# A change to a kernel

A Trainium2 kernel in raw Bass. Each change is traced through the code before it is run; then its result is given, and at the end why.

## The inputs

From the reference program:

~~~python
D_MODEL = 1024
BATCH = 1
SEQ = 256
DEPTH = 2
CHUNK = 64
HEAD_DIM = 64
ROPE_THETA = 10000.0
EPS = 1e-6
A_Q_HEADS = (D_MODEL // 2) // HEAD_DIM
A_KV_HEADS = A_Q_HEADS // 4
A_WINDOW = 128
A_PREV_CHUNKS = A_WINDOW // CHUNK
B_KEY_DIM = 128
B_VAL_DIM = 128
B_HEADS = (D_MODEL // 2) // B_VAL_DIM
B_BLOCK = 32
C_HEADS = D_MODEL // HEAD_DIM
C_PREV_CHUNKS = 8
REL_CLIP = 128
D_FF = 2816
CONV_WIDTH = 3
A_Q_DIM = A_Q_HEADS * HEAD_DIM
A_KV_DIM = A_KV_HEADS * HEAD_DIM
B_QK_DIM = B_HEADS * B_KEY_DIM
B_V_DIM = B_HEADS * B_VAL_DIM
EVEN_IN = A_Q_DIM + 2 * A_KV_DIM + 2 * B_QK_DIM + 2 * B_V_DIM
EVEN_MIX = A_Q_DIM + B_V_DIM
EVEN_SPLITS = (A_Q_DIM,
               A_Q_DIM + A_KV_DIM,
               A_Q_DIM + 2 * A_KV_DIM,
               A_Q_DIM + 2 * A_KV_DIM + B_QK_DIM,
               A_Q_DIM + 2 * A_KV_DIM + 2 * B_QK_DIM,
               A_Q_DIM + 2 * A_KV_DIM + 2 * B_QK_DIM + B_V_DIM)
C_DIM = C_HEADS * HEAD_DIM
ODD_IN = 3 * C_DIM
DEPTH_2 = 1
def setup_inputs(seed=0):
    out = dict(first_inputs(seed))
    for name, value in second_inputs(seed + 1).items():
        if name != "x":
            out[name + "_2"] = value
    return out
def setup_inputs(seed=0):
    import zlib
    import numpy as np
    out = dict(_drawn_inputs(seed))
    spreads = {}
    factors = {'even_sinks': 8.0,
     'hgrn_norm_w': 2.735,
     'ffn_conv_b': 3.299,
     'g_mix_2': 3.317,
     'b_forget_2': 40.728,
     'g_q_moba_2': 8.0,
     'g_k_moba_2': 8.0,
     'g_q_fox_2': 8.0,
     'g_k_fox_2': 8.0,
     'g_q_mem_2': 8.0,
     'g_k_mem_2': 8.0,
     'g_mem_2': 8.0,
     'g_ffn_2': 4.08}
    for name, (base, spread) in spreads.items():
        noise = np.random.default_rng([zlib.crc32(name.encode()), seed]).standard_normal(out[name].shape)
        drawn = base * np.exp(spread * noise) if base else spread * noise
        out[name] = jnp.asarray(drawn.astype(out[name].dtype))
    for name, factor in factors.items():
        out[name] = (out[name] * factor).astype(out[name].dtype)
    return out
~~~

## The kernel

This version passes the check below. Parts that the changes do not touch are left out, as marked.

~~~python
from contextlib import ExitStack
import numpy as np
import concourse.bass as bass
from concourse import mybir
F32 = mybir.dt.float32
F32R = mybir.dt.float32r
U32 = mybir.dt.uint32
ALU = mybir.AluOpType
ACT = mybir.ActivationFunctionType
AX = mybir.AxisListType
P = 128
S = 256
NT = S // P
# ... lines 14 to 17 left out
HD = 64
# ... lines 19 to 21 left out
BLK = 32
# ... lines 23 to 27 left out
STREAM = [
# ... lines 29 to 31 left out
    ("odd_v", 8, 1, 1024), ("odd_qk", 16, 8, 128), ("odd_out", 8, 1, 1024),
# ... lines 33 to 37 left out
FIRST, COUNT, WIDTH, NK, COLS = {}, {}, [], {}, {}
for _name, _n, _k, _c in STREAM:
    FIRST[_name], COUNT[_name], NK[_name], COLS[_name] = len(WIDTH), _n, _k, _c
# ... lines 41 to 47 left out
DIST = {"up0": (1, 0), "up1": (1, 0), "up2": (1, 0), "odd_qk": (7, 1), "odd_out": (7, 1), "lead1": (7, 1),
# ... lines 49 to 51 left out
def ring():
# ... lines 53 to 56 left out
    for n in range(UNITS):
        both, last_owner = [], -1
        for i, size in enumerate((HI_RING, LO_RING)):
            if n < last("fill") + FEW:
                size -= kept
            elif n == last("fill") + FEW:
# ... lines 63 to 160 left out
def build(nc, dram, out):
    with ExitStack() as ctx:
# ... lines 163 to 165 left out
        def sem(name):
            sems[name] = ctx.enter_context(nc.semaphore(name))
            return sems[name]
# ... lines 169 to 181 left out
        pr = sb("pr", [2, 512])
# ... lines 183 to 204 left out
        tot = sb("tot", [20, 2])
        rec = sb("rec", [20, 2])
        snk, esnk = top[:, 8:16, :], tot[:, 8:16, :]
# ... lines 208 to 254 left out
        ps = ctx.enter_context(nc.psum_tensor("ps", [P, 8, 512], F32))
# ... lines 256 to 277 left out
        out_in, half_made = sem("out_in"), sem("half_made")
        hi_done, lo_done = sem("hi_done"), sem("lo_done")
        unit_used = sem("unit_used")
        tile_done = sem("tile_done")
        set_up = sem("set_up")
        scaled_ms, summed_ms, rooted = sem("scaled_ms"), sem("summed_ms"), sem("rooted")
        squared, weighed, normed, resid = sem("squared"), sem("weighed"), sem("normed"), sem("resid")
        turned, y_hi_done, y_lo_done = sem("turned"), sem("y_hi_done"), sem("y_lo_done")
        head_sq, head_sum, head_ms, head_root = sem("head_sq"), sem("head_sum"), sem("head_ms"), sem("head_root")
# ... lines 287 to 293 stand in the diff
        low_part, summed = sem("low_part"), sem("summed")
        hmul, h_hi_done, h_lo_done = sem("hmul"), sem("h_hi_done"), sem("h_lo_done")
        fill_evac, hg_evac, affine, key_made = sem("fill_evac"), sem("hg_evac"), sem("affine"), sem("key_made")
        mk_ready, mk_turned, mk_evac = sem("mk_ready"), sem("mk_turned"), sem("mk_evac")
        dve_sink, act_sink = sem("dve_sink"), sem("act_sink")
        roped, a_turned, a_evac = sem("roped"), sem("a_turned"), sem("a_evac")
        lb_sub, lb_sig, lb_done = sem("lb_sub"), sem("lb_sig"), sem("lb_done")
        qf_evac, f_done, ln_done, cum_done = sem("qf_evac"), sem("f_done"), sem("ln_done"), sem("cum_done")
        exp_done, last_done, exp3_done, dec_done = sem("exp_done"), sem("last_done"), sem("exp3_done"), sem("dec_done")
# ... lines 303 to 305 left out
        q_evac, k_evac, v_evac = (sem(x) for x in ("q_evac", "k_evac", "v_evac"))
# ... lines 307 to 312 left out
        br_hi, br_lo, br_used = sem("br_hi"), sem("br_lo"), sem("br_used")
        br_sum, merged_hi, merged_lo = sem("br_sum"), sem("merged_hi"), sem("merged_lo")
        block = ctx.enter_context(nc.Block())
        ATT = {"a": (0, 8, HD), "c": (8, 16, HD), "m": (24, 8, HD), "f": (32, 8, HD), "x": (40, 4, P)}
        COLUMN = {"a": 0, "c": 0, "m": 0, "f": 8, "x": 16}
        def third_heads(k):
            n = 2 * k
            return [("m", n), ("m", n + 1)] if n < 8 else [("f", n - 8), ("f", n - 7)] if n < 16 else [("x", n - 16), ("x", n - 15)]
# ... lines 321 to 325 left out
        junk = [sc, pr]
# ... lines 327 to 348 left out
        def scaled_count(a):
            return a + 1 - ATT["c"][0]
# ... lines 351 to 365 left out
        def _(sp):
# ... lines 367 to 370 left out
            def bias_load(hh):
                if hh < 4:
                    sp.wait_ge(unit_used, last("down0"))
                else:
                    sp.wait_ge(row_max, ATT["c"][0] + hh - 3)
                sp.dma_start(bias[:, hh % 4, :], dram["rel"][hh]).then_inc(bias_in[hh % 4], 16)
            BIAS_AT = {last("down0") + RAW + 1: range(4)}
            for j in range(1, 7):
                BIAS_AT[FIRST["odd_qk"] + 2 * j + RAW + 2] = (2 * j + 2, 2 * j + 3)
# ... lines 380 to 392 left out
            GAIN_AT = {FIRST["fill"] + 4: (2, 3), FIRST["up0"] + 10: (4, 5), FIRST["odd_qk"] + 4: (6, 7), FIRST["up1"] + 10: (8, 9),
# ... lines 394 to 423 left out
        def _(pool):
# ... lines 425 to 438 left out
            def head_roots(i, nh, d):
                pool.wait_ge(head_sum, i + 1)
                pool.tensor_scalar(hm[:, i % 2, :nh], hs[:, i % 2, :nh], 1.0 / d, EPS, ALU.mult, ALU.add).then_inc(head_ms, 1)
# ... lines 442 to 455 left out
            for t in range(NT):
                pool.wait_ge(mem_in[t], 16)
                for c in range(2):
                    cols = slice(512 * c, 512 * c + 512)
                    pool.tensor_tensor(xhat[:, t, cols], mem_x[:, t, cols], gain[:, 1, cols], ALU.mult).then_inc(weighed, 1)
# ... lines 461 to 464 left out
            pool.tensor_tensor(whole(hd), whole(hk), whole(hd), ALU.mult).then_inc(dec_done, 1)
            pool.tensor_tensor(whole(hq), whole(hq), whole(he), ALU.mult).then_inc(dec_done, 1)
            pool.wait_ge(const_in, 16 * 8)
            pool.wait_ge(hg_evac, 1)
            for t in range(NT):
                pool.tensor_tensor(hg[:, t, :], hg[:, t, :], hw[:, :], ALU.mult).then_inc(gated, 1)
# ... lines 471 to 485 left out
        def _(act):
            done = [0]
            def round_unit(n):
                w = WIDTH[n]
                act.wait_ge(raw_in[n % RAW], 16 * (n // RAW + 1))
                act.activation(hi_at(n)[:, :w], raw_at(n)[:, :w], ACT.Copy).then_inc(hi_done, 1)
            def units(upto):
                while done[0] < upto:
                    round_unit(done[0])
                    done[0] += 1
            def square(g, t, halves, waits):
                for i in range(2):
# ... lines 498 to 500 left out
                    act.activation(junk[t][:, i, :], halves[i], ACT.Square, scale=D ** -0.5,
# ... lines 502 to 508 left out
            def turned_hi(stage, base, dst, tiles=(0, 1)):
                for t in tiles:
                    for kh in range(2):
                        act.wait_ge(turned, turns_before(stage) + 2 * t + kh + 1)
                        act.activation(token_half(dst, kh, t), split4(bank(base + 2 * t + kh)), ACT.Copy).then_inc(y_hi_done, 1)
# ... lines 514 to 526 left out
                    act.wait_ge(head_sum, i - 1)
                act.activation(head_junk(i)[:, :nh * d].rearrange("p (a b) -> p a b", a=nh), src, ACT.Square).then_inc(head_sq, 1)
            def exps(stage, hh):
                a, col = ATT[stage][0] + hh, COLUMN[stage] + hh
                act.wait_ge(maxed, a + 1)
                if a >= 2:
                    act.wait_ge(probs_turned, a - 1)
                for t in range(NT):
                    c = slice(256 * t, 256 * t + 256) if stage == "x" else slice(P * t, P + 256 * t)
# ... lines 536 to 541 stand in the diff
                def copy(j):
                    act.wait_ge(hmul, J0 + j + 1)
                    act.activation(h_hi[:, j, :], pt[:, j % 2, :S], ACT.Copy).then_inc(h_hi_done, 1)
                act.wait_ge(lead_made, 2 * layer + 1)
                act.activation(xhat[:, 0, 0:512], bank(2 if layer == 1 else 0), ACT.Copy).then_inc(lead_copied, 1)
                act.wait_ge(lead_made, 2 * layer + 2)
                act.activation(xhat[:, 0, 512:768], lead_place(layer, 2, 0), ACT.Copy).then_inc(lead_copied, 1)
                units(up + 10)
                act.wait_ge(unit_used, up + 4)
                act.activation(xhat[:, 1, 0:512], bank(0 if layer == 1 else 2), ACT.Copy).then_inc(lead_copied, 1)
                for j in range(KF):
                    if j < LEADS:
                        act.wait_ge(lead_turned, LEADS * layer + j + 1)
                    else:
                        act.wait_ge(unit_used, up + 2 * j + 2)
                        act.activation(pr[:, j % 2, :].rearrange("p (a b) -> p a b", a=2), both_parts(j, 1), ACT.Copy).then_inc(low_part, 1)
# ... lines 558 to 560 left out
                    g = up_place(j, 0) if j < LEADS else pr[:, j % 2, 0:S]
                    if layer < 2:
                        act.activation(sc[:, j % 2, :S], g, ACT.Identity, scale=conv[:, layer, j, 2:3],
# ... lines 564 to 577 left out
                if layer == 0:
                    for t in range(NT):
                        act.wait_ge(mk_turned, t + 1)
                        act.activation(mk_t[:, :, t * P:(t + 1) * P], split4(bank(2 + t)), ACT.Copy).then_inc(mk_evac, 1)
                units(last(f"down{layer}"))
            def input_hi(t, kh):
                act.wait_ge(input_weighed, 2 * t + kh + 1)
                act.activation(token_half(y_hi, kh, t), split4(pt[:, kh, :]), ACT.Copy).then_inc(y_hi_done, 1)
# ... lines 586 to 598 left out
            for t in range(NT):
                act.wait_ge(rooted, norm_count(1, t))
                for c in range(2):
                    act.wait_ge(weighed, half_count(1, t, c))
                    cols = slice(512 * c, 512 * c + 512)
                    act.activation(xhat[:, t, cols], xhat[:, t, cols], ACT.Copy, scale=rstd[:, 1, t:t + 1]).then_inc(normed, 1)
# ... lines 605 to 614 left out
            act.activation(whole(hk), whole(hf), ACT.Copy, scale=-1.0, bias=1.0).then_inc(key_made, 1)
# ... lines 616 to 619 left out
            act.activation(hq[:, 0:2, :].rearrange("p a b -> p (a b)"), bank(2), ACT.Copy).then_inc(qf_evac, 1)
            act.wait_ge(cum_done, 1)
            act.activation(whole(he), whole(hc), ACT.Exp).then_inc(exp_done, 1)
            act.activation(whole(hd), whole(hc), ACT.Exp, scale=-1.0).then_inc(exp_done, 1)
# ... lines 624 to 627 left out
            act.activation(hq[:, 2:4, :].rearrange("p a b -> p (a b)"), bank(3), ACT.Copy).then_inc(qf_evac, 1)
            units(last("even_i"))
            for b in range(2):
                act.wait_ge(a_turned, b + 1)
                act.activation(q_t[:, :, b * P:(b + 1) * P], split4(bank(b)), ACT.Copy, scale=HD ** -0.5).then_inc(a_evac, 1)
            act.wait_ge(a_turned, 3)
            act.activation(k_t[:, :], ps[:, 6, :S], ACT.Copy).then_inc(a_evac, 1)
            units(FIRST["fill"] + 2)
            for t in range(NT):
                act.wait_ge(kend_turned, t + 1)
                act.activation(kend[:, t, :], bank(7 - t), ACT.Copy).then_inc(kend_evac, 1)
            def fill_copy(p):
                act.wait_ge(unit_used, FIRST["fill"] + 2 * p + 2)
                dst = (hg, mk, mv)[p // 2][:, :, 256 * (p % 2):256 * (p % 2) + 256]
                act.activation(dst, bank(6).rearrange("p (t c) -> p t c", t=NT), ACT.Copy).then_inc(fill_evac, 1)
            def even_hi(kh, t, i):
                act.wait_ge(turned, 4 * 2 + i)
                act.activation(token_half(y_hi, kh, t), split4(bank(EVEN_TURN[kh][t])), ACT.Copy).then_inc(y_hi_done, 1)
# ... lines 646 to 672 left out
            def out_hi(e):
                act.wait_ge(mixed, ATT["c"][0] + 4 * e + 4)
                act.activation(y2_hi[:, 2 * e:2 * e + 2, :], mixed_bank(2 * e), ACT.Copy).then_inc(y_hi_done, 1)
            units(last("odd_v") + 4)
            act.wait_ge(unit_used, last("odd_v"))
            act.activation(v1[:, 0, :], two_banks(4), ACT.Copy).then_inc(v_evac, 1)
            act.activation(warm[:, :], half[:, 8:16], ACT.Exp)
            for j in range(9):
                if j < 8:
                    act.wait_ge(unit_used, FIRST["odd_qk"] + 2 * j + 1)
                    act.activation(q1_t[:, j, :], qk_place(j, 0), ACT.Copy, scale=HD ** -0.5).then_inc(q_evac, 1)
                units(FIRST["odd_qk"] + 2 * j + 6)
# ... lines 685 to 692 stand in the diff
            norms_between(6, 2, (6, 0), "odd_out", 6, 4)
            feed_forward(1)
            norms_between(8, 3, (4, 6), "down1", 7, 0)
            units(last("moba_qk") + 2)
            act.wait_ge(unit_used, last("moba_qk"))
            act.activation(qkm[:, 0, :], two_banks(4), ACT.Copy).then_inc(m_evac, 1)
            units(last("moba_qk") + 4)
            act.wait_ge(m_evac, 2)
            for t in range(NT):
# ... lines 702 to 704 left out
            act.activation(v2[:, 0, :], two_banks(0), ACT.Copy).then_inc(v2_evac, 1)
            units(last("fox_qk") + 2)
            act.wait_ge(unit_used, last("fox_qk"))
            act.activation(qkf[:, 0, :], two_banks(4), ACT.Copy).then_inc(f_evac, 1)
# ... lines 709 to 715 left out
            for t in range(NT):
                act.activation(qc[:, t, :], bank(2 * t), ACT.Copy).then_inc(c_evac, 1)
# ... lines 718 to 722 left out
            def gate_copy(u):
                act.wait_ge(unit_used, FIRST["gates"] + 2 * u + 2)
                act.activation(gate[:, 2 * u:2 * u + 2, :].rearrange("p a b -> p (a b)"), bank(6 + u % 2), ACT.Copy).then_inc(gate_evac, 1)
            def heads_copy(first, n, dst, q_tiles, base):
                for b in range(n):
                    kh, t = b % 2, b // 2
                    act.wait_ge(heads_turned, first + b + 1)
                    act.activation(token_half(dst, kh, t), split4(bank(base + b)), ACT.Copy,
                                   scale=HD ** -0.5 if kh == 0 else 1.0).then_inc(heads_evac, 1)
            def branch_hi(i):
                act.wait_ge(mixed, (28, 32, 36, 40, 42, 44)[i])
                act.activation(branch_y(0, i // 2)[:, 2 * (i % 2):2 * (i % 2) + 2, :], mixed_bank(2 * i), ACT.Copy).then_inc(br_hi, 1)
# ... lines 735 to 739 left out
            for k in range(10):
                units(FIRST["gates"] + 2 * k + 8)
                for stage, hh in third_heads(k):
                    exps(stage, hh)
                if k == 0:
                    for t in range(NT):
                        act.wait_ge(heads_turned, 8 + t + 1)
                        act.activation(qc_t[:, :, t * P:(t + 1) * P], split4(bank(4 + t)), ACT.Copy, scale=P ** -0.5).then_inc(heads_evac, 1)
                if k == 1:
                    act.wait_ge(forget, 1)
                    act.activation(fz[:, 2, :], fz[:, 1, :], ACT.Exp, scale=-1.0).then_inc(forget_e, 1)
                    act.wait_ge(forget_e, 1)
# ... lines 752 to 759 stand in the diff
            act.wait_ge(gate_evac, 12)
            for b in range(3):
                units(FIRST["branches"] + 2 * b + 4)
                g = gate[:, 8 * b:8 * b + 8, :].rearrange("p a b -> p (a b)")
                act.activation(g, g, ACT.Sigmoid).then_inc(gate_sig, 1)
                if b == 0:
                    branch_hi(5)
            units(FIRST["merge_out"] + 4)
            for c in range(2):
                act.wait_ge(br_sum, 2 + c + 1)
                act.activation(h_hi[:, 4 * c:4 * c + 4, :], m_sum[:, 4 * c:4 * c + 4, :], ACT.Copy).then_inc(merged_hi, 1)
# ... lines 771 to 780 left out
        def _(pe):
            def wait_unit(n):
                pe.wait_ge(lo_done, n + 1)
            def tokens_unit(name, n, t, base, y, splits, lo_last=False, y_lo_at=None):
                yh, yl = y
                k, tok = n - FIRST[name], slice(t * P, (t + 1) * P)
                for i, (x, w) in enumerate(((yh, hi_at), (yl, hi_at), (yh, lo_at)) if lo_last else ((yh, hi_at), (yh, lo_at), (yl, hi_at))):
                    if i == 2 and lo_last:
                        wait_unit(n)
                    if i == 2 and y_lo_at is not None:
                        pe.wait_ge(y_lo_done, y_lo_at)
# ... lines 792 to 802 left out
            def tokens_by(name, base, y, splits=((0, 512), (512, 512)), entry=None, stage=None, before_last=lambda: None, needs=None, turn_next=lambda: None):
# ... lines 804 to 806 left out
                def by_tile(first, count, leads, is_tail):
                    for n in range(first, first + count):
# ... lines 809 to 815 left out
                        if leads and n == n0 + 4:
                            pe.wait_ge(y_lo_done, 4 * stage + 2)
# ... lines 818 to 834 left out
                if stage is not None and lead:
                    by_tile(n, lead, True, False)
                    n += lead
                    pe.wait_ge(y_lo_done, 4 * stage + 4)
# ... lines 839 to 850 left out
            def features_of(n, outs, y, nk=KD, cols=P, stage=None):
                pe.wait_ge(lo_done, n + 1)
                yh, yl = y
                for f, dst in enumerate(outs):
                    for k in range(nk):
                        if stage is not None and k % 4 == 0:
                            pe.wait_ge(y_lo_done, 4 * stage + 3 + k // 4)
                        at = slice(k * cols + f * P, k * cols + (f + 1) * P)
# ... lines 859 to 861 left out
            def features_pair(n, dst):
                pe.wait_ge(lo_done, n + 1)
                for k in range(KD):
                    at = slice(k * P, (k + 1) * P)
# ... lines 866 to 877 left out
            def enter(stage, base, name, out_base, ready=normed, counts=None, y=None, turned_first=False, **more):
# ... lines 879 to 882 left out
                pe.wait_ge(y_lo_done, 4 * stage + 1)
# ... lines 884 to 891 left out
            def operands(stage, hh):
                if stage == "a":
                    g, p = hh // 4, hh % 4
                    r = slice(64 * g, 64 * g + 64)
# ... lines 896 to 898 left out
                r = slice(64 * (hh % 2), 64 * (hh % 2) + 64)
# ... lines 900 to 906 left out
            def scores(stage, hh):
                a = ATT[stage][0] + hh
# ... lines 909 to 911 left out
                for t in range(NT):
# ... lines 913 to 916 left out
                    if stage == "f":
                        r = slice(64 * (hh % 2), 64 * (hh % 2) + 64)
                        mm = pe.matmul(dst, pick[r, hh, :], ncum[r, :n], start=False, stop=True)
                mm.then_inc(scored, 1)
            def turn_probs(stage, hh):
                a = ATT[stage][0] + hh
                if stage == "a":
                    pe.wait_ge(powed, a + 1)
                else:
                    pe.wait_ge(probs_scaled, scaled_count(a))
                if a >= 2:
                    pe.wait_ge(probs_copied, a - 1)
                for i in range(4 if stage == "x" else 3):
                    to = (0, 2, 1, 3)[i] if stage == "x" else i
                    mm = pe.transpose(ps[:, 2 + a % 2, to * P:(to + 1) * P], pr[:, a % 2, i * P:(i + 1) * P], ident[:, :])
                mm.then_inc(probs_turned, 1)
# ... lines 933 to 941 left out
            def mix_pair(stage, p):
                a = ATT[stage][0] + 2 * p
                pe.wait_ge(probs_copied, a + 2)
                dst = mixed_bank(p)[:, p % 2, :]
                for kt in range(NT):
                    for i in range(2):
                        _, _, v = operands(stage, 2 * p + i)
                        mm = pe.matmul(dst[HD * i:HD * i + HD, kt * P:S], v(kt), pt[:, (a + i) % 2, S * kt:S * kt + (S, P)[kt]],
                                       start=kt == 0, stop=kt == 1, skip_group_check=True)
                        if kt == 1:
                            mm.then_inc(mixed, 1)
            def mix_memory(hh):
                a = ATT["x"][0] + hh
# ... lines 955 to 978 left out
            pe.wait_ge(y_lo_done, 8)
# ... lines 980 to 993 left out
            def fill(first, a, b):
                for i, k in ((first + step // KD, step % KD) for step in range(a, b)):
# ... lines 996 to 999 left out
                    n, c = FIRST["fill"] + 2 * p + k // 4, slice(256 * (k % 4), 256 * (k % 4) + 256)
# ... lines 1001 to 1007 left out
            def kv(b):
                if b:
                    pe.wait_ge(stated, b)
                r = slice(BLK * (b % 4), BLK * (b % 4) + BLK)
# ... lines 1012 to 1015 left out
            def hgrn(t):
                for hh in range(HB):
                    cols = slice(hh * P, (hh + 1) * P)
# ... lines 1019 to 1026 left out
            def even_part(u, t):
                n, k, tok = FIRST["even_out"] + u, (u + 4) % 8, slice(t * P, (t + 1) * P)
# ... lines 1029 to 1044 left out
            for t in range(NT):
                tok = slice(t * P, (t + 1) * P)
# ... lines 1047 to 1053 left out
            for s in range(8):
# ... lines 1055 to 1073 left out
                turn_probs("a", s)
# ... lines 1075 to 1077 left out
            pe.wait_ge(y_lo_done, 9)
# ... lines 1079 to 1087 left out
            pe.wait_ge(y_lo_done, 10)
            even_part(0, 1)
            pe.wait_ge(y_lo_done, 11)
# ... lines 1091 to 1093 left out
            pe.wait_ge(y_lo_done, 12)
# ... lines 1095 to 1098 left out
            def feed_forward(layer, stage, base, turn_next=lambda: None):
                up = FIRST[f"lead{layer}"]
                def lead(t):
                    tok = slice(t * P, (t + 1) * P)
                    for j in range(LEADS):
                        for half_ in range(2):
# ... lines 1105 to 1109 left out
                            elif t == 0:
# ... lines 1111 to 1114 left out
                            for i, (x, w) in enumerate(order):
                                if last_lead and i == 2:
                                    wait_unit(n)
                                if j == 0 and i == 2:
                                    pe.wait_ge(y_lo_done, 4 * stage + 2 * t + half_ + 1)
                                for kk in range(4):
                                    k, c = 4 * half_ + kk, slice(256 * kk, 256 * kk + 256)
# ... lines 1122 to 1142 left out
                for j in range(4, KF):
                    if j in (5, 6):
                        pe.wait_ge(hmul, KF * layer + 2 * j - 8 - j // 6)
                    elif j >= 7:
# ... lines 1147 to 1151 left out
                    pe.wait_ge(mk_ready, 2)
                    for t in range(NT):
                        turn_heads(mk, t, 0, 2 + t, mk_turned)
                tokens_by(f"down{layer}", 4, (h_hi, h_lo), needs=lambda u: (h_lo_done, KF * layer + u + 1),
                          turn_next=turn_next)
            feed_forward(0, 3, 4, lambda: turn_normed(4, 0, 0))
            enter(4, 0, "odd_v", 4, turned_first=True)
            def qk_half(j, f):
                n = FIRST["odd_qk"] + 2 * j + f
# ... lines 1161 to 1167 stand in the diff
                if t == 0:
                    wait_unit(n)
                    pe.wait_ge(y_lo_done, 4 * 5 + k // 2 + 1)
                for x, w in ((y2_hi, hi_at), (y2_hi, lo_at), (y2_lo, hi_at)):
                    for c in range(2):
                        mm = pe.matmul(ps[:, (6, 0)[t] + c, :], x[:, k, tok], w(n)[:, 512 * c:512 * c + 512],
                                       start=k == 0 and x is y2_hi and w is hi_at, stop=k == KD - 1 and x is y2_lo)
# ... lines 1175 to 1203 stand in the diff
                mm = out_part(k, 0)
            mm.then_inc(tile_done, 1)
            for k in range(1, 8):
                if k == 6:
                    turn_normed(6, 4, 0)
                out_part(k, 1)
            feed_forward(1, 6, 4, lambda: turn_normed(7, 0, 0))
            enter(7, 0, "moba_qk", 4, turned_first=True)
# ... lines 1212 to 1226 left out
            pe.wait_ge(f_evac, 2)
            for b in range(4):
                pe.wait_ge(m_ready, b // 2 + 1)
                turn_heads(qkm, b // 2, 512 * (b % 2), 2 + b, heads_turned)
            gate_unit(0)
            pe.wait_ge(heads_evac, 4)
            for b in range(4):
                pe.wait_ge(f_ready, b // 2 + 1)
                turn_heads(qkf, b // 2, 512 * (b % 2), 2 + b, heads_turned)
# ... lines 1236 to 1241 stand in the diff
                        mix_memory(hh)
                    elif hh % 2 == 0:
                        mix_pair(stage, hh // 2)
# ... lines 1245 to 1265 stand in the diff
                    pe.wait_ge(br_lo, 4)
                    mix_heads(third_heads(9))
                    pe.wait_ge(gate_evac, 12)
                pe.wait_ge(br_lo, 2 * b + 2)
                if u >= 2:
                    pe.wait_ge(br_used, u - 1)
                ys = tuple((lambda k, part=part: branch_y(part, b)[:, k, :]) for part in range(2))
                for i in range(2):
                    n = FIRST["branches"] + 2 * u + i
# ... lines 1275 to 1280 left out
        def _(dve):
# ... lines 1282 to 1286 left out
            def units(upto):
                while done[0] < upto:
                    split_unit(done[0])
                    done[0] += 1
            def link(ins):
                links[0] += 1
                ins.then_inc(dve_link, 1)
                dve.wait_ge(dve_link, links[0])
            def gain_wait(g):
                dve.wait_ge(gain_in[g % 2], 16 * ((g + 1) // 2))
            def weigh(g, t, halves, order=(0, 1), waits=None):
                if t == 0:
                    gain_wait(g)
                for i, c in enumerate(order):
                    if waits is not None:
                        dve.wait_ge(*waits[i])
                    cols = slice(512 * c, 512 * c + 512)
                    dve.tensor_tensor(xhat[:, t, cols], halves[c], gain[:, g % 2, cols], ALU.mult).then_inc(weighed, 1)
            def norm(g, r, t, src):
# ... lines 1306 to 1308 left out
                scale(g, t)
            def scale(g, t):
                dve.wait_ge(rooted, norm_count(g, t))
                for c in range(2):
                    dve.wait_ge(weighed, half_count(g, t, c))
                    cols = slice(512 * c, 512 * c + 512)
                    dve.tensor_scalar(xhat[:, t, cols], xhat[:, t, cols], rstd[:, g % 2, t:t + 1], None, ALU.mult).then_inc(normed, 1)
            def turned_lo(stage, base, dst, dst_hi, tiles=(0, 1)):
                for t in tiles:
                    for kh in range(2):
                        dve.wait_ge(y_hi_done, 4 * stage + 2 * t + kh + 1)
                        dve.tensor_tensor(token_half(dst, kh, t), split4(bank(base + 2 * t + kh)),
                                          token_half(dst_hi, kh, t).bitcast(F32), ALU.subtract).then_inc(y_lo_done, 1)
# ... lines 1322 to 1326 left out
            def add_product(g, p, t):
# ... lines 1328 to 1330 left out
                for c in range(2):
                    cols = slice(512 * c, 512 * c + 512)
                    dve.scalar_tensor_tensor(h[:, t, cols], xhat[:, t, cols], rstd[:, g % 2, t:t + 1], h[:, t, cols],
                                             ALU.mult, ALU.add).then_inc(resid, 1)
                dve.wait_ge(resid, 4 * p + 2 * t + 2)
            def norms_between(g, p, base, name, stage, turn_base):
# ... lines 1337 to 1342 left out
                scale(g + 1, 0)
# ... lines 1344 to 1350 left out
                scale(g + 1, 1)
                units(last(name) + 6)
                turned_lo(stage, turn_base, y_lo, y_hi, (1,))
            def add_residual(name, base, t):
                for c in range(2):
# ... lines 1356 to 1359 left out
                    cols = slice(512 * c, 512 * c + 512)
# ... lines 1361 to 1366 left out
            def head_scale(i, out_, src, nh, d):
                dve.wait_ge(head_root, i + 1)
                link(dve.tensor_tensor(out_, src, hr[:, i % 2, :nh].rearrange("p (a b) -> p a b", b=1).to_broadcast([P, nh, d]), ALU.mult))
            def head_gains(out_, nh, d, off):
                g = head_gain[:, off:off + d].rearrange("p (a b) -> p a b", a=1).to_broadcast([P, nh, d])
                return dve.tensor_tensor(out_, out_, g, ALU.mult)
            def heads_view(ap, d):
                return ap.rearrange("p (a b) -> p a b", b=d)
            def scores_max(stage, hh):
                a, col = ATT[stage][0] + hh, COLUMN[stage] + hh
# ... lines 1377 to 1379 left out
                if stage == "x":
                    dve.tensor_reduce(top[:, col, :], ps[:, a % 2, :].rearrange("p (t k) -> p t k", t=NT), AX.X, ALU.max).then_inc(row_max, 1)
                else:
                    if stage == "c":
                        dve.wait_ge(bias_in[hh % 4], 16 * (hh // 4 + 1))
                    for t in range(NT):
                        c = slice(P * t, P + S * t)
# ... lines 1387 to 1390 left out
                        ins = dve.tensor_tensor_reduce(sc[:, a % 2, c], ps[:, a % 2, c], add, 1.0, init, ALU.add, ALU.max,
                                                       top[:, col, t:t + 1])
                    ins.then_inc(row_max, 1)
                dve.wait_ge(row_max, a + 1)
                dve.tensor_scalar(neg[:, col, :], top[:, col, :], -1.0, None, ALU.mult).then_inc(maxed, 1)
            def probs_copy(stage, hh):
                a = ATT[stage][0] + hh
                n = 512 if stage == "x" else 384
                dve.wait_ge(probs_turned, a + 1)
                if a >= 2:
                    dve.wait_ge(mixed, a - 1)
                dve.tensor_copy(pt[:, a % 2, :n], ps[:, 2 + a % 2, :n]).then_inc(probs_copied, 1)
            def scale_outputs():
                dve.wait_ge(powed, 8)
                link(dve.reciprocal(rec[:, 0:8, :], tot[:, 0:8, :]))
                dve.wait_ge(mixed, 8)
# ... lines 1407 to 1420 stand in the diff
                units(up + 10)
                dve.wait_ge(unit_used, up + 6)
                dve.tensor_copy(xhat[:, 1, 512:768], lead_place(layer, 2, 1)).then_inc(lead_copied, 1)
                for j in range(KF):
                    x, v = (up_place(j, 0), up_place(j, 1)) if j < LEADS else (pr[:, j % 2, 0:S], pr[:, j % 2, S:])
                    if j >= LEADS:
                        p = pr[:, j % 2, :].rearrange("p (a b) -> p a b", a=2)
                        dve.wait_ge(low_part, sums(layer, j))
# ... lines 1429 to 1431 left out
                    if layer < 2:
                        c = sc[:, j % 2, :S]
                        dve.wait_ge(conv_begun, J0 + j + 1)
                        link(dve.scalar_tensor_tensor(c[:, 1:S], x[:, 0:S - 1], conv[:, layer, j, 1:2], c[:, 1:S], ALU.mult, ALU.add))
                        dve.scalar_tensor_tensor(c[:, 2:S], x[:, 0:S - 2], conv[:, layer, j, 0:1], c[:, 2:S],
                                                 ALU.mult, ALU.add).then_inc(conv_done, 1)
# ... lines 1438 to 1441 left out
                    dve.tensor_tensor(pt[:, j % 2, :S], v, sc[:, j % 2, S:], ALU.mult).then_inc(hmul, 1)
# ... lines 1443 to 1451 left out
            def scale_input(t):
                dve.wait_ge(x_in[t], 16)
                dve.wait_ge(rooted, norm_count(0, t))
                for c in range(2):
                    cols = slice(512 * c, 512 * c + 512)
                    dve.tensor_scalar(xhat[:, t, cols], h[:, t, cols], rstd[:, 0, t:t + 1], None, ALU.mult).then_inc(normed, 1)
            def weigh_input(t, kh):
                dve.wait_ge(turned, 2 * t + kh + 1)
                g = first_gain[:, 4 * kh:4 * kh + 4].rearrange("p (a b) -> p a b", b=1).to_broadcast([P, 4, P])
                dve.tensor_tensor(split4(pt[:, kh, :]), split4(bank(2 * t + kh)), g, ALU.mult).then_inc(input_weighed, 1)
            def input_lo(t, kh):
                dve.wait_ge(y_hi_done, 2 * t + kh + 1)
                dve.tensor_tensor(token_half(y_lo, kh, t), split4(pt[:, kh, :]), token_half(y_hi, kh, t).bitcast(F32),
                                  ALU.subtract).then_inc(y_lo_done, 1)
# ... lines 1466 to 1486 left out
            dve.tensor_scalar(lb[:, 1, :], lb[:, 0, :], -1.0, 1.0, ALU.mult, ALU.add).then_inc(lb_done, 1)
            dve.wait_ge(unit_used, last("even_a"))
            for t in range(NT):
# ... lines 1490 to 1493 left out
                dve.tensor_tensor(o[:, :, 0:32], x[:, :, 0:32], cos, ALU.mult)
                dve.tensor_tensor(o[:, :, 32:64], x[:, :, 32:64], cos, ALU.mult)
                dve.tensor_tensor(w[:, :, 0:32], x[:, :, 32:64], nsin, ALU.mult)
                dve.tensor_copy(va[:, t, :], two_banks(4 + 2 * t)[:, 640:768])
                link(dve.tensor_tensor(w[:, :, 32:64], x[:, :, 0:32], sin, ALU.mult))
# ... lines 1499 to 1504 left out
            for hh in range(HB):
                ins = dve.tensor_scalar(hf[:, hh, :], hf[:, hh, :], lb[:, 1, hh:hh + 1], lb[:, 0, hh:hh + 1], ALU.mult, ALU.add)
            ins.then_inc(affine, 1)
# ... lines 1508 to 1510 left out
            for hh in range(HB):
                ins = dve.tensor_tensor_scan(hc[:, hh, :], keep[:, :], hf[:, hh, :], 0.0, ALU.mult, ALU.add)
            ins.then_inc(cum_done, 1)
# ... lines 1514 to 1520 left out
            dve.tensor_tensor(whole(hc), whole(hk), whole(hf), ALU.mult).then_inc(dec_done, 1)
# ... lines 1522 to 1533 left out
            def new_state(b):
# ... lines 1535 to 1540 left out
                for hh in range(HB):
                    ins = dve.scalar_tensor_tensor(state[b][:, hh, :], state[b - 1][:, hh, :], decay[:, hh, b, BLK - 1:BLK],
                                                   kv[:, hh, :], ALU.mult, ALU.add)
                ins.then_inc(stated, 1)
            def hgrn_scale(t):
# ... lines 1546 to 1548 left out
                dve.tensor_tensor(xhat[:, t, 512:1024], xhat[:, t, 512:1024], hg[:, t, :], ALU.mult).then_inc(hgrn_out, 1)
            def even_lo(kh, t, i):
                dve.wait_ge(y_hi_done, 4 * 2 + i)
                dve.tensor_tensor(token_half(y_lo, kh, t), split4(bank(EVEN_TURN[kh][t])), token_half(y_hi, kh, t).bitcast(F32),
                                  ALU.subtract).then_inc(y_lo_done, 1)
            for hh in range(8):
# ... lines 1555 to 1570 left out
                probs_copy("a", hh)
# ... lines 1572 to 1575 left out
            link(dve.tensor_tensor(tot[:, 0:8, :], tot[:, 0:8, :], esnk, ALU.add))
# ... lines 1577 to 1586 left out
            def out_lo(e):
                dve.wait_ge(y_hi_done, 4 * 5 + e + 1)
                dve.tensor_tensor(y2_lo[:, 2 * e:2 * e + 2, :], mixed_bank(2 * e), y2_hi[:, 2 * e:2 * e + 2, :].bitcast(F32),
                                  ALU.subtract).then_inc(y_lo_done, 1)
            units(last("odd_v") + 4)
            dve.wait_ge(unit_used, last("odd_v"))
            dve.tensor_copy(v1[:, 1, :], two_banks(6)).then_inc(v_evac, 1)
            dve.wait_ge(turned, 20)
            for j in range(9):
# ... lines 1596 to 1614 stand in the diff
            norms_between(6, 2, (6, 0), "odd_out", 6, 4)
            feed_forward(1)
            norms_between(8, 3, (4, 6), "down1", 7, 0)
            units(last("moba_qk") + 2)
            dve.wait_ge(unit_used, last("moba_qk"))
            dve.tensor_copy(qkm[:, 1, :], two_banks(6)).then_inc(m_evac, 1)
            units(last("moba_qk") + 4)
            for t in range(NT):
                head_sums(4 + t, 16, HD)
            n = last("moba_qk") + 6
            units(n)
            for t in range(NT):
# ... lines 1627 to 1629 left out
                link(head_gains(v[:, 8:16], 8, HD, 64))
# ... lines 1631 to 1635 left out
                dve.tensor_tensor(w[0], x1, cos, ALU.mult)
                dve.tensor_tensor(w[1], x2, nsin, ALU.mult)
                dve.tensor_tensor(w[2], x2, cos, ALU.mult)
                link(dve.tensor_tensor(w[3], x1, sin, ALU.mult))
# ... lines 1640 to 1659 left out
            link(dve.tensor_scalar(fz[:, 0, :], ps[:, 1, 0:S], lb_in[:, 8:9], None, ALU.add))
            dve.scalar_tensor_tensor(fz[:, 1, :], fz[:, 0, :], -1.0, fz[:, 0, :], ALU.mult, ALU.max).then_inc(forget, 1)
            dve.tensor_scalar(fz[:, 4, :], fz[:, 0, :], -1.0, 0.0, ALU.mult, ALU.max).then_inc(z_done, 1)
# ... lines 1663 to 1667 left out
                head_scale(8 + t, v, v, 4, P)
                head_gains(v, 4, P, 256).then_inc(c_ready, 1)
            def branch_lo(i):
                rows = slice(2 * (i % 2), 2 * (i % 2) + 2)
                dve.wait_ge(br_hi, i + 1)
                dve.tensor_tensor(branch_y(1, i // 2)[:, rows, :], mixed_bank(2 * i), branch_y(0, i // 2)[:, rows, :].bitcast(F32),
                                  ALU.subtract).then_inc(br_lo, 1)
            units(FIRST["gates"] + 6)
            for k in range(10):
# ... lines 1677 to 1696 stand in the diff
                dve.tensor_tensor(h_lo[:, 4 * c:4 * c + 4, :], m_sum[:, 4 * c:4 * c + 4, :], h_hi[:, 4 * c:4 * c + 4, :].bitcast(F32),
                                  ALU.subtract).then_inc(merged_lo, 1)
            for u in range(6):
                b, c = u // 2, u % 2
                if u == 1:
                    branch_lo(5)
                units(FIRST["branches"] + (4, 6, 9, 12, 14, 15)[u])
                if u == 5:
                    merged_low(0)
# ... lines 1706 to 1710 left out
                if b == 0:
                    dve.tensor_tensor(m, src, g, ALU.mult).then_inc(br_used, 1)
                else:
                    dve.tensor_tensor(g, src, g, ALU.mult).then_inc(br_used, 1)
# ... lines 1715 to 1722 left out
            scale(10, 0)
# ... lines 1724 to 1729 left out
            scale(10, 1)
# ... lines 1731 to 1748 left out
~~~

## The check

Each version is built for the chip and then run in the instruction-level simulator with its race detector on. The run must end, and the outputs must be finite and agree with the reference within bounds. A version can fail by a data race, a semaphore race, a deadlock, NaN or inf, wrong values, a read of memory that it has not written, or a refusal by the build. The simulator fills memory that was never written with NaN and refuses most reads of bytes that still belong to an earlier tile. The race detector takes semaphore waits and drains, with what follows from them, as order. Queue order serves between TensorE's matmuls and transposes, except in the row-tile case below; on another engine it does not order a compute instruction's write after an earlier compute instruction's read, whatever the distance. It also counts as data races, when nothing orders them, two engines on one PSUM bank and 32-partition quadrant, reads included; two matmuls from different row tiles of one tiling mode into one bank and quadrant; and two Pool instructions in which different Q7 cores both read or both write the same 16 partitions, the cores being counted from each operand's start partition. A wait on an engine's compute instruction covers its earlier compute instructions. Most reads of SBUF or PSUM bytes last written under another tensor's name are refused, padding included.

## Change 1, to the kernel above

~~~diff
--- before.py
+++ after.py
@@ -287,7 +287,7 @@
         dve_link, act_link = sem("dve_link"), sem("act_link")
         scored, row_max, maxed, powed = sem("scored"), sem("row_max"), sem("maxed"), sem("powed")
         probs_turned, probs_copied, mixed = sem("probs_turned"), sem("probs_copied"), sem("mixed")
-        probs_scaled = sem("probs_scaled")
+        sums_inverted, probs_scaled = sem("sums_inverted"), sem("probs_scaled")
         attended = sem("attended")
         conv_begun, conv_done, glued = sem("conv_begun"), sem("conv_done"), sem("glued")
         lead_made, lead_copied, lead_turned = sem("lead_made"), sem("lead_copied"), sem("lead_turned")
@@ -536,6 +536,13 @@
                     src = ps[:, a % 2, c] if stage == "x" else sc[:, a % 2, c]
                     e = act.activation(pr[:, a % 2, c], src, ACT.Exp, bias=neg[:, col, t:t + 1], accum_out=tot[:, col, t:t + 1])
                 e.then_inc(powed, 1)
+            def scale_probs(stage, hh):
+                a, col = ATT[stage][0] + hh, COLUMN[stage] + hh
+                act.wait_ge(sums_inverted, scaled_count(a))
+                for t in range(NT):
+                    c = slice(S * t, S * t + S) if stage == "x" else slice(P * t, P + S * t)
+                    e = act.activation(pr[:, a % 2, c], pr[:, a % 2, c], ACT.Copy, scale=rec[:, col, t:t + 1])
+                e.then_inc(probs_scaled, 1)
             def feed_forward(layer):
                 up = FIRST[f"lead{layer}"]
                 J0 = KF * layer
@@ -685,8 +692,11 @@
                 if j >= 1:
                     exps("c", 2 * j - 2)
                     exps("c", 2 * j - 1)
-                if j in (4, 6, 8):
-                    out_hi((j - 4) // 2)
+                    scale_probs("c", 2 * j - 2)
+                    scale_probs("c", 2 * j - 1)
+                if j in (5, 7):
+                    out_hi((j - 5) // 2)
+            out_hi(2)
             units(last("odd_out"))
             out_hi(3)
             units(last("odd_out") + 2)
@@ -752,8 +762,11 @@
                     act.activation(fz[:, 3, :], fz[:, 2, :], ACT.Ln, bias=1.0).then_inc(forget_l, 1)
                 if k >= 1:
                     gate_copy(k + 1)
-                if k >= 3 and k % 2 == 1:
-                    branch_hi((k - 3) // 2)
+                for stage, hh in third_heads(k):
+                    scale_probs(stage, hh)
+                if k in (4, 6, 8):
+                    branch_hi(k // 2 - 2)
+            branch_hi(3)
             gate_copy(11)
             act.activation(warm[:, :], half[:, 8:16], ACT.Sigmoid)
             branch_hi(4)
@@ -1161,7 +1174,7 @@
                 if j == 1:
                     pe.wait_ge(v_evac, 2)
                 if j >= 2:
-                    pe.wait_ge((q_evac, k_evac)[f], j - 1)
+                    pe.wait_ge((q_evac, k_evac)[f], j)
                 features_of(n, [qk_place(j, f)], of_tiles(Y)).then_inc(unit_used, 1)
             def out_part(k, t):
                 n, tok = FIRST["odd_out"] + k, slice(t * P, (t + 1) * P)
@@ -1175,29 +1188,31 @@
                 if t == 1:
                     mm.then_inc(unit_used, 1)
                 return mm
-            for j in range(9):
+            def turn_pair(p):
+                turn_probs("c", 2 * p)
+                turn_probs("c", 2 * p + 1)
+            for j in range(10):
                 if j < 8:
                     qk_half(j, 0)
-                if j >= 1:
+                if 1 <= j < 9:
                     pe.wait_ge(q_evac, j)
                     pe.wait_ge(k_evac, j)
                     scores("c", 2 * j - 2)
                     scores("c", 2 * j - 1)
                 if j >= 2:
-                    if j in (6, 8):
-                        pe.wait_ge(y_lo_done, 4 * 5 + j // 2 - 2)
-                    mix_pair("c", j - 2)
+                    turn_pair(j - 2)
+                if j >= 3:
+                    if j in (7, 9):
+                        pe.wait_ge(y_lo_done, 4 * 5 + (j - 5) // 2)
+                    mix_pair("c", j - 3)
                 if j < 8:
                     qk_half(j, 1)
-                else:
+                elif j == 8:
                     out_part(0, 0)
                     out_part(1, 0)
-                if j >= 1:
-                    turn_probs("c", 2 * j - 2)
-                    turn_probs("c", 2 * j - 1)
-            out_part(2, 0)
+                    out_part(2, 0)
+            out_part(3, 0)
             mix_pair("c", 7)
-            out_part(3, 0)
             pe.wait_ge(row_max, ATT["c"][0] + 16)
             out_part(0, 1)
             for k in range(4, 8):
@@ -1236,6 +1251,9 @@
             gate_unit(1)
             pe.wait_ge(heads_evac, 8)
             pe.wait_ge(z_done, 1)
+            def turn_pairs(k):
+                for stage, hh in third_heads(k):
+                    turn_probs(stage, hh)
             def mix_heads(heads):
                 for stage, hh in heads:
                     if stage == "x":
@@ -1245,21 +1263,24 @@
             for k in range(10):
                 if k == 4:
                     pe.wait_ge(ncum_done, 1)
-                now, before = third_heads(k), third_heads(k - 1) if k else []
-                for stage, hh in now:
+                for stage, hh in third_heads(k):
                     scores(stage, hh)
                 if k == 0:
                     for t in range(NT):
                         pe.wait_ge(c_ready, t + 1)
                         turn_heads(qc, t, 0, 4 + t, heads_turned)
-                if k == 1:
+                if k == 2:
                     pe.wait_ge(heads_evac, 10)
-                if k >= 5 and k % 2 == 1:
-                    pe.wait_ge(br_lo, (k - 3) // 2)
-                mix_heads(before)
+                if k:
+                    turn_pairs(k - 1)
+                if k in (6, 8):
+                    pe.wait_ge(br_lo, k // 2 - 2)
+                if k >= 2:
+                    mix_heads(third_heads(k - 2))
                 gate_unit(k + 2)
-                for stage, hh in now:
-                    turn_probs(stage, hh)
+            turn_pairs(9)
+            pe.wait_ge(br_lo, 3)
+            mix_heads(third_heads(8))
             for u in range(6):
                 b = u // 2
                 if u == 1:
@@ -1407,14 +1428,10 @@
                 for t in range(NT):
                     dve.tensor_tensor(heads_view(xhat[:, t, 0:512], HD), heads_view(bank(4 + t), HD),
                                       rec[:, 0:8, t:t + 1].to_broadcast([P, 8, HD]), ALU.mult).then_inc(attended, 1)
-            def scale_probs(stage, hh):
+            def sums_inverse(stage, hh):
                 a, col = ATT[stage][0] + hh, COLUMN[stage] + hh
                 dve.wait_ge(powed, a + 1)
-                link(dve.reciprocal(rec[:, col, :], tot[:, col, :]))
-                for t in range(NT):
-                    c = slice(S * t, S * t + S) if stage == "x" else slice(P * t, P + S * t)
-                    ins = dve.tensor_scalar(pr[:, a % 2, c], pr[:, a % 2, c], rec[:, col, t:t + 1], None, ALU.mult)
-                ins.then_inc(probs_scaled, 1)
+                dve.reciprocal(rec[:, col, :], tot[:, col, :]).then_inc(sums_inverted, 1)
             def feed_forward(layer):
                 up = FIRST[f"lead{layer}"]
                 J0 = KF * layer
@@ -1596,19 +1613,22 @@
                 if j >= 1:
                     scores_max("c", 2 * j - 2)
                     scores_max("c", 2 * j - 1)
+                if j >= 2:
+                    probs_copy("c", 2 * j - 4)
+                    probs_copy("c", 2 * j - 3)
+                units(FIRST["odd_qk"] + 2 * j + 5)
                 if j >= 1:
-                    units(FIRST["odd_qk"] + 2 * j + 5)
-                    scale_probs("c", 2 * j - 2)
-                    scale_probs("c", 2 * j - 1)
-                units(FIRST["odd_qk"] + 2 * j + 6)
+                    sums_inverse("c", 2 * j - 2)
+                    sums_inverse("c", 2 * j - 1)
                 if j < 8:
                     dve.wait_ge(unit_used, FIRST["odd_qk"] + 2 * j + 2)
                     dve.tensor_copy(k1_t[:, j, :], qk_place(j, 1)).then_inc(k_evac, 1)
-                if j >= 1:
-                    probs_copy("c", 2 * j - 2)
-                    probs_copy("c", 2 * j - 1)
-                if j in (4, 6, 8):
-                    out_lo((j - 4) // 2)
+                units(FIRST["odd_qk"] + 2 * j + 6)
+                if j in (5, 7):
+                    out_lo((j - 5) // 2)
+            probs_copy("c", 14)
+            probs_copy("c", 15)
+            out_lo(2)
             units(last("odd_out"))
             out_lo(3)
             units(last("odd_out") + 2)
@@ -1677,20 +1697,24 @@
                 now = third_heads(k)
                 for stage, hh in now:
                     scores_max(stage, hh)
+                if k:
+                    for stage, hh in third_heads(k - 1):
+                        probs_copy(stage, hh)
                 units(FIRST["gates"] + 2 * k + 7)
                 for stage, hh in now:
-                    scale_probs(stage, hh)
+                    sums_inverse(stage, hh)
                 units(FIRST["gates"] + 2 * k + 8)
-                for stage, hh in now:
-                    probs_copy(stage, hh)
-                if k >= 3 and k % 2 == 1:
-                    branch_lo((k - 3) // 2)
+                if k in (4, 6, 8):
+                    branch_lo(k // 2 - 2)
                 if k == 2:
                     dve.wait_ge(forget_l, 1)
                     dve.wait_ge(z_done, 1)
                     dve.tensor_tensor(nlf, fz[:, 4, :], fz[:, 3, :], ALU.add).then_inc(nlf_ready, 1)
                     dve.wait_ge(nlf_ready, 1)
                     dve.tensor_tensor_scan(ncum[:, :], ones[:, :], nlf, 0.0, ALU.mult, ALU.add).then_inc(ncum_done, 1)
+            for stage, hh in third_heads(9):
+                probs_copy(stage, hh)
+            branch_lo(3)
             branch_lo(4)
             def merged_low(c):
                 dve.wait_ge(merged_hi, c + 1)
~~~

### Trace

1. The diff in order.
- Semaphore `sums_inverted` is added.
- ACT gains `scale_probs`, in place on `pr[:, a % 2]` with `rec` as scale. It increments `probs_scaled`.
- ACT odd loop: `scale_probs` follows the exps, and `out_hi` moves to j = 5, 7 and after the loop.
- ACT gates loop: `scale_probs` follows `gate_copy`, and `branch_hi` moves to k = 4, 6, 8 and after.
- PE `qk_half` waits for count j, not j-1.
- PE odd loop: ten trips. Turns lag one trip, mixes two, and `out_part(2, 0)` moves into j = 8.
- PE gates loop: the same lags, with new `br_lo` and `heads_evac` points.
- DVE `scale_probs` becomes `sums_inverse`. `probs_copy` lags one trip, and `out_lo` and `branch_lo` move.

2. Who scales, and is it legal? `act.activation(pr[...], pr[...], ACT.Copy, scale=rec[:, col, t:t + 1])` uses a per-partition SBUF scale. The Trainium skill's ScalarE page allows scale as a `[128,1]` pointer operand, and `xhat` is already scaled this way by `rstd`. Slices match: t=0 gives 0:128 and t=1 gives 128:384, as in `exps`; "x" gives 0:256 and 256:512.

3. Is the read of `pr` after `exps` on the same queue ordered? `exps` increments `powed`; DVE waits `powed, a + 1`, then its reciprocal increments `sums_inverted`; ACT waits `scaled_count(a)` = a-7. For c head 0 (a=8) that is 1; for x head 3 (a=43) it is 36. DVE calls run c 0..15, then m, f, x, so counts match heads. The chain covers `tot`, `rec` and `pr`. The removed `link` guarded the old DVE read of `rec`, now on ACT behind the semaphore.

4. Reuse of `pr`: `exps` of head a waits `probs_turned, a - 1`, meaning head a-2 is turned. The turn waits `probs_scaled, scaled_count(a)`, so it follows the scale. Closed.

5. Odd loop, is there a cycle? Trip j=1: PE scores heads 0, 1; DVE takes maxima, ACT does exps, DVE inverts, ACT scales. No turn is needed, since head 0 has a=8 and the count 7 comes from stage "a". Trip j=2: PE scores heads 2, 3, waiting `k_evac` 2 (DVE trip 1), then `turn_pair(0)` needs `probs_scaled` 1 and 2 (ACT trip 1). Meanwhile exps of head 2 need head 0 turned: PE is past scores and turns it. DVE's `probs_copy` of head 0 sits before the inverse of head 2 and needs only the turn and earlier mixes.

6. Middle trip j=5: PE scores 8, 9, turns heads 6, 7 (needs heads 4, 5 copied, DVE trip 4), then `mix_pair(2)` (heads 4, 5 copied). DVE copies head 6 after `mixed` reaches head 4, which `mix_pair(2)` supplies. Nothing PE needs here comes from later than DVE or ACT trip 4. Acyclic.

7. Last trips. j=8: scores 14, 15; turns 12, 13; `mix_pair(5)`; `out_part(0..2, 0)`. The third waits `y_lo_done` 22, from `out_lo(1)` at DVE trip 7, fed by `out_hi(1)` on `mixed` for pairs 2, 3, finished at PE j=6. Unit 2 of `odd_out` is odd_qk+18; DVE's `units(+21)` at j=8 covers it. j=9: turns 14, 15; waits 22; `mix_pair(6)`. DVE then copies 14 and 15, needing pair 6 mixed, and `mix_pair(7)` follows. `out_lo(2)` needs `out_hi(2)`, on pairs 4, 5 mixed by j=8. No stop.

8. Does a mix overwrite an unread group? Groups two apart appear to share a bank (the body of `mixed_bank` is left out). Pair 4 at j=7 waits (7-5)//2 = 1, count 21, group 0; pair 6 at j=9 waits 22, group 1. Matching.

9. Why the stricter `q_evac` wait? Previously the turns at trip j-1 implied ACT's copy of q for j-1. Turns now lag, so that implication went; `(q_evac, k_evac)[f], j` states it directly. It is met by ACT or DVE trip j-1. `out_part` in banks 6, 7 follows the waits for 8.

10. Do scores overwrite banks 0, 1 still being read? PE once turned heads of trip j-1 before scoring trip j. In the odd loop `pe.wait_ge(k_evac, j)` covers DVE's trip j-1, whose `scores_max` came earlier on that queue, so the reads are closed even without lines 909-911.

11. The gates loop has no such k wait. At k=9 `scores("x", 2)` (a=42) writes bank 0, last read by `exps("x", 0)` on ACT directly: `src = ps[:, a % 2, c] if stage == "x"`. The old order had `turn_probs` of trip 8 first, which implied `powed`; now it comes after. Is there a wait? Lines 909-911 of `scores`, between `a = ...` and the t loop, are left out; `a` is computed there and is not otherwise used except in the destination or a wait. The verdict cannot rest on an unseen omission, yet this is the most exposed place. For m and f the same lines would need only `row_max`.

12. Gates loop progress. k=0: scores, then qc turned to banks 4, 5. k=1: `turn_pairs(0)` uses banks 2, 3 after `heads_evac` 8. k=2: `heads_evac` 10, then m pair 0 mixes, the first write of banks 4, 5. k=6: `br_lo` 1, from `branch_lo(0)` at DVE k=4, on `mixed` 28 (m heads 0..3, done at PE k=3). k=8: `br_lo` 2, with `branch_hi(1)` at k=6 on 32 (done at k=5). After the loop: `turn_pairs(9)`, `br_lo` 3 with `branch_hi(2)` at k=8 on 36 (done k=7), then x heads 0, 1. DVE's tail copies x heads 2, 3 after those mixes; `branch_lo(3)` needs 40, done at k=9. `br_lo` 4 before `mix_heads(third_heads(9))`. All counts close.

13. Units: DVE at gates k has already reached +2k+6 from trip k-1, which covers `gate_unit(k + 2)` (units +2k+4, +2k+5). `probs_copy` before `units(+2k+7)` needs PE turns and mixes only, so no loop arises with ACT's `units(+2k+8)`. `ncum_done` at k=4 follows DVE k=2; `forget_l` comes at ACT k=1.

14. Reuse of `pt` and banks 2, 3: `probs_copy` waits `mixed, a - 1`, and turns wait `probs_copied, a - 1`; both kept in the lagged order. `rec` columns shared by c and m are separated by the whole chain through `probs_scaled`, turn and copy. Each of `probs_scaled` and `sums_inverted` has one incrementing engine.

15. Weighing: counts, lags and banks agree wherever printed. The riskiest access is `scores` in stage "x" writing a bank that ACT's exps read; its closing line would be in 909-911. The rest closes on `sums_inverted`, `probs_scaled`, `probs_turned`, `probs_copied`, `mixed`, `q_evac`, `k_evac`, `y_lo_done` and `br_lo`, among others. The forecast is a pass, with a PSUM race as the residual risk.

Verdict before the run: it passes the check (chance of passing: 77 in 100).

### Result

The version passed the check. It also gave the right result on a Trainium2 chip.

## Why change 1 passed

A near version failed with a data race:

~~~text
PsumBankConflict: PSUM bank conflict (core 0): PE WRITE(ps) and the earlier Activation READ(ps) both use PSUM bank 6, partitions 0-31, and nothing orders them: the earlier instruction is Activation instruction #306 and engine PE is only synchronized with Activation instructions through #304.
Prior Instruction I-1692 : ACT Activation wait:S[unit_used]>=117 out=[dt.float32@q1_t_set+256:[[2048, 128], [1, 256]]] in=[dt.float32@ps_set+3328:[[4096, 128], [1, 256]], 0, 0.125, 0] func=ActivationFunctionType.Copy  update:S[q_evac]++1
[cut]
~~~

From that version to this one:

~~~diff
--- before.py
+++ after.py
@@ -1175,5 +1175,5 @@
                     pe.wait_ge(v_evac, 2)
                 if j >= 2:
-                    pe.wait_ge((q_evac, k_evac)[f], j - 1)
+                    pe.wait_ge((q_evac, k_evac)[f], j)
                 features_of(n, [qk_place(j, f)], of_tiles(Y)).then_inc(unit_used, 1)
             def out_part(k, t):
~~~

The tightest place is bank 6, where the q halves land. The near version's message gives ACT's read as `ps_set+3328`, which is 6 × 512 + 256, and its output as `q1_t_set+256`. That is the copy of `qk_place(1, 0)`, the second half of bank 6. The PE write must be `qk_half(2, 0)` into the same bank, since the one changed line is its wait and trip 2's own wait for `q_evac` 2 comes right after it: with `j - 1` it waited only for `q_evac` 1, the copy for j = 0, so ACT #306 stood unordered ("only synchronized ... through #304"). With `j` it waits for 2.

In the kernel before the change `j - 1` sufficed because trip 1 ended with `turn_probs("c", 0)` and `turn_probs("c", 1)`. Those waited on `probs_scaled`, incremented by DVE after `dve.wait_ge(powed, a + 1)`, and ACT's exps come after its q copy in the same trip. Turning now happens in the next trip, after `qk_half(j, 0)`, so that implied order is gone. For the k half, `pe.wait_ge(k_evac, j)` before `scores` already covers it.

The deciding rule, two engines on one bank and quadrant, reads included, is stated in the check, in the message and on the PSUM page of the Trainium skill. The given chip result is right as well.

The trace in hindsight. The forecast was right. Step 9 decided it: it names the order that the moved turns used to imply and the wait that replaces it, which the near version's message confirms.

Step 12 is false in "the first write of banks 4, 5": `turn_heads(qc, t, 0, 4 + t, heads_turned)` writes them at k = 0. That the m mixes use those banks rests on the left-out `mixed_bank`, as does the bank sharing in step 8.

Step 11 stayed open on lines left out of `scores`. The result settles for the simulator that the x scores at k = 9 are ordered after ACT's reads of that bank. Step 15 ranks that place as riskiest, while the run points at the `q_evac` wait.

To carry over. When a wait-carrying step such as a turn is moved a trip later, list which reads of the other engines it had ordered before the next PSUM write. Check that each bank's own evacuation count now covers every half of the bank, since the conflict goes by bank and quadrant.
